# A change to a kernel

A Trainium2 kernel in raw Bass. Each change is traced through the code before it is run; then its result is given, and at the end why.

## The inputs

From the reference program:

~~~python
D_MODEL = 1024
BATCH = 1
SEQ = 1024
DEPTH = 2
CHUNK = 64
QBLOCK = 128
PLE_DIM = 256
EPS = 1e-6
NEG_INF = -1e30
MLA_HEADS = 8
MLA_NOPE = 64
MLA_ROPE = 32
MLA_V = 64
MLA_Q_LORA = 384
MLA_KV_LORA = 256
ROPE_THETA = 10000.0
CHK_HEADS = 8
CHK_DIM = 64
LEFT_CHUNKS = 8
REL_CLIP = 256
FOX_HEADS = 16
FOX_DIM = 64
MLA_WIDTH = MLA_HEADS * MLA_V
CHK_WIDTH = CHK_HEADS * CHK_DIM
FOX_WIDTH = FOX_HEADS * FOX_DIM
AB_SIZES = (MLA_Q_LORA, MLA_KV_LORA, MLA_ROPE, MLA_WIDTH, CHK_WIDTH, CHK_WIDTH, CHK_WIDTH, CHK_WIDTH)
AB_IN = sum(AB_SIZES)
FOX_SIZES = (FOX_WIDTH, FOX_WIDTH, FOX_WIDTH, FOX_WIDTH, FOX_HEADS)
FOX_IN = sum(FOX_SIZES)
N_AB = (DEPTH + 1) // 2
N_FOX = DEPTH // 2
kernel_name = 'hybrid_mla_chunkrel_fox_trunk'
_drawn_inputs = setup_inputs
def setup_inputs(seed: int = 0) -> dict:
    key = jax.random.key(seed)
    ks = jax.random.split(key, 24)
    def nrm(k, shape, scale):
        return jax.random.normal(k, shape, jnp.float32) * scale
    def gain(k, shape):
        return 1.0 + nrm(k, shape, 0.05)
    offsets = jax.random.randint(ks[2], (BATCH, 1), 0, 4096, dtype=jnp.int32)
    positions = offsets + jnp.arange(SEQ, dtype=jnp.int32)[None, :]
    return {
        'x': nrm(ks[0], (BATCH, SEQ, D_MODEL), 1.0),
        'p': nrm(ks[1], (DEPTH, BATCH, SEQ, PLE_DIM), 1.0),
        'positions': positions,
        'norm_g': gain(ks[3], (DEPTH, D_MODEL)),
        'ab_w_in': nrm(ks[4], (N_AB, D_MODEL, AB_IN), D_MODEL ** -0.5),
        'mla_q_norm': gain(ks[5], (N_AB, MLA_Q_LORA)),
        'mla_w_uq': nrm(ks[6], (N_AB, MLA_Q_LORA, MLA_HEADS * (MLA_NOPE + MLA_ROPE)), MLA_Q_LORA ** -0.5),
        'mla_kv_norm': gain(ks[7], (N_AB, MLA_KV_LORA)),
        'mla_w_ukv': nrm(ks[8], (N_AB, MLA_KV_LORA, MLA_HEADS * (MLA_NOPE + MLA_V)), MLA_KV_LORA ** -0.5),
        'mla_q_gain': gain(ks[9], (N_AB, MLA_NOPE + MLA_ROPE)),
        'mla_k_gain': gain(ks[10], (N_AB, MLA_NOPE + MLA_ROPE)),
        'chk_q_gain': gain(ks[11], (N_AB, CHK_DIM)),
        'chk_k_gain': gain(ks[12], (N_AB, CHK_DIM)),
        'chk_rel_bias': nrm(ks[13], (N_AB, CHK_HEADS, 2 * REL_CLIP + 1), 0.1),
        'ab_w_out': nrm(ks[14], (N_AB, MLA_WIDTH + CHK_WIDTH, D_MODEL), (MLA_WIDTH + CHK_WIDTH) ** -0.5),
        'fox_w_in': nrm(ks[15], (N_FOX, D_MODEL, FOX_IN), D_MODEL ** -0.5),
        'fox_b_f': 2.0 + nrm(ks[16], (N_FOX, FOX_HEADS), 0.1),
        'fox_q_gain': gain(ks[17], (N_FOX, FOX_DIM)),
        'fox_k_gain': gain(ks[18], (N_FOX, FOX_DIM)),
        'fox_w_out': nrm(ks[19], (N_FOX, FOX_WIDTH, D_MODEL), FOX_WIDTH ** -0.5),
        'pe_w': nrm(ks[20], (DEPTH, PLE_DIM, D_MODEL), PLE_DIM ** -0.5),
        'pe_gate_norm': gain(ks[21], (DEPTH, D_MODEL)),
        'pe_gate_w': nrm(ks[22], (DEPTH, D_MODEL, D_MODEL), D_MODEL ** -0.5),
    }
def setup_inputs(seed=0):
    import zlib
    import numpy as np
    out = dict(_drawn_inputs(seed))
    spreads = {}
    factors = {'norm_g': 3.229,
     'mla_q_norm': 8.0,
     'mla_kv_norm': 8.0,
     'mla_q_gain': 8.0,
     'mla_k_gain': 8.0,
     'chk_q_gain': 8.0,
     'chk_k_gain': 8.0,
     'chk_rel_bias': 8.0,
     'fox_b_f': 16.186,
     'fox_q_gain': 7.658,
     'fox_k_gain': 7.649,
     'pe_gate_norm': 23.195}
    for name, (base, spread) in spreads.items():
        noise = np.random.default_rng([zlib.crc32(name.encode()), seed]).standard_normal(out[name].shape)
        drawn = base * np.exp(spread * noise) if base else spread * noise
        out[name] = __import__('jax').numpy.asarray(drawn.astype(out[name].dtype))
    for name, factor in factors.items():
        out[name] = (out[name] * factor).astype(out[name].dtype)
    return out
~~~

## The kernel

This version passes the check below. Parts that the changes do not touch are left out, as marked.

~~~python
from contextlib import ExitStack
import numpy as np
import concourse.bass as bass
from concourse import mybir
F32 = mybir.dt.float32
F32R = mybir.dt.float32r
BF16 = mybir.dt.bfloat16
I32 = mybir.dt.int32
ALU = mybir.AluOpType
ACT = mybir.ActivationFunctionType
AX_X = mybir.AxisListType.X
AX_XY = mybir.AxisListType.XY
P = 128
D = 1024
S = 1024
KD = D // P
ST = S // P
HALF = 512
# ... lines 19 to 24 left out
NOPE, ROPE, VDIM = 64, 32, 64
QK = NOPE + ROPE
MROWS = QK + 8
QLORA, KVLORA = 384, 256
# ... lines 29 to 33 left out
CLIP = 256
FH = 16
# ... lines 36 to 42 left out
def wait(eng, sem, value):
    if isinstance(value, int) and value <= 0:
        return
    eng.wait_ge(sem, value)
def build(nc, x, p, positions, norm_g, ab_w_in, mla_q_norm, mla_w_uq, mla_kv_norm, mla_w_ukv,
# ... lines 48 to 51 left out
    def dram(name, shape):
        return nc.dram_tensor(name, shape, F32, kind="Internal").ap()
    s_h = dram("s_h", [ST, P, D])
    s_q = dram("s_q", [2, FH, 64, S])
    s_k = dram("s_k", [2, FH, 64, S])
    s_v = dram("s_v", [FH, P, ST, P])
    s_g = dram("s_g", [FH, 64, S])
    s_mq = dram("s_mq", [2, HEADS, QK, S])
    s_mk = dram("s_mk", [2, HEADS, QK, S])
    f_q = dram("f_q", [2, FH, 64, S])
    f_k = dram("f_k", [2, FH, 64, S])
    f_v = dram("f_v", [FH, P, ST, P])
    f_g = dram("f_g", [FH, 64, S])
    s_cum = dram("s_cum", [FH, 3, S])
    s_rel = dram("s_rel", [HEADS, 768])
# ... lines 67 to 72 stand in the diff
            self.stack, self.tag, self.numbers = stack, tag, []
        def sb(self, name, shape, dt=F32):
            return self.stack.enter_context(nc.sbuf_tensor(f"{self.tag}_{name}", shape, dt))
        def ps(self, name, shape, dt=F32):
            return self.stack.enter_context(nc.psum_tensor(f"{self.tag}_{name}", shape, dt))
        def sem(self, name):
            handle = self.stack.enter_context(nc.semaphore(f"{self.tag}_{name}"))
            self.numbers.append(handle.num)
            return handle
# ... lines 82 to 87 left out
    G = Space(top, "g")
    a_hi = G.sb("a_hi", [P, KD, S], F32R)
    a_lo = G.sb("a_lo", [P, KD, S], F32R)
    ident = G.sb("ident", [P, P])
    gcol = G.sb("gcol", [P, 6])
    b_f = G.sb("b_f", [FH, 1])
# ... lines 94 to 111 left out
        for dst, src in pairs:
# ... lines 113 to 115 left out
    tail_stored = G.sem("tail_stored")
    TAIL = 2
# ... lines 118 to 121 left out
        def __init__(self, sp, cap, table, early=0, ready=0):
# ... lines 123 to 187 left out
    def stage_ab():
        with ExitStack() as st:
# ... lines 190 to 237 left out
            rows_made = sp.sem("rows_made")
            x_sq, x_inv, x_root, x_made = sp.sem("x_sq"), sp.sem("x_inv"), sp.sem("x_root"), sp.sem("x_made")
            summed = sp.sem("summed")
            squared, inverted, rooted, scaled = (sp.sem(n) for n in ("squared", "inverted", "rooted", "scaled"))
# ... lines 242 to 267 left out
            NU = len(units)
# ... lines 269 to 347 left out
            def v_of(u):
                both = acc[:, banks[u][0]:banks[u][-1] + 1, :].rearrange("q b n -> q (b n)")
# ... lines 350 to 357 left out
            with nc.Block() as block:
                @block.sync
                def _(sync):
                    def load_x(t):
                        sync.dma_start(xr[:, t % 4, :], x[0, t * P:(t + 1) * P, :]).then_inc(x_in[t % 4], 16)
                    def store(o, dst, src, dst_lo=None, src_lo=None):
# ... lines 364 to 367 left out
                        sync.dma_start(dst, src).then_inc(stored[o % 4] if o < outs - TAIL else tail_stored, 16)
# ... lines 369 to 444 left out
                    for n in range(4):
                        sync.wait_ge(stored[n], 16 * sum(stores[n:outs - TAIL:4]))
                @block.scalar
                def _(act):
                    act.dma_start(g_norm[:], norm_g[0:1, :].to_broadcast([P, D])).then_inc(gain_in, 16)
                    act.dma_start(g_lat[:, 0:QLORA], mla_q_norm[0:1, :].to_broadcast([P, QLORA])).then_inc(lat_in, 16)
# ... lines 451 to 541 left out
                def _(pool):
# ... lines 543 to 553 left out
                    pool.dma_start(m_ones.rearrange("r (t n) -> r t n", n=CHUNK),
                                   ones_of[0:3, :].unsqueeze(1).to_broadcast([3, S // CHUNK, CHUNK])).then_inc(rows_stored, 16)
# ... lines 556 to 561 left out
                    for rows, cols in ((slice(0, CHUNK), slice(BAND - CHUNK, BAND)), (slice(CHUNK, P), slice(0, CHUNK))):
                        pool.dma_start(s_bias[:, rows, cols].rearrange("h q n -> q h n"),
                                       far_off[rows, :].unsqueeze(1).to_broadcast([CHUNK, HEADS, CHUNK])).then_inc(skewed, 16)
                    pool.wait_ge(skewed, 16 * (HEADS + 2))
                @block.tensor
                def _(pe):
# ... lines 568 to 571 left out
                    def x_turn(t):
                        pe.wait_ge(x_made, t + 1)
                        for i in range(2):
                            j = jobs_at["xt", t] + i
                            tp_ready(j)
                            for k in range(4):
                                last = nc.tensor.transpose(tp[:, j % 2, k * P:(k + 1) * P],
                                                           xr[:, t % 4, (4 * i + k) * P:(4 * i + k + 1) * P], ident[:])
                            last.then_inc(turned, 1)
                    def turn(u):
# ... lines 582 to 592 left out
                        for i, group in enumerate(blocks):
                            j = jobs_at["t", u] + i
                            tp_ready(j)
                            for m, (src, rows) in enumerate(group):
                                last = nc.tensor.transpose(tp[0:rows, j % 2, m * P:(m + 1) * P], src, ident[:])
                            last.then_inc(turned, 1)
                    def tokens(dst, c, t, m_hi, m_lo, n0, n, ready=None):
                        kt = table[c][0]
                        w_hi, w_lo = wt.halves(c)
                        for k in range(kt):
                            if ready:
                                ready(k)
                            for a, w in ((m_hi, w_hi), (m_hi, w_lo), (m_lo, w_hi)):
                                last = nc.tensor.matmul(dst, a[:, k, t * P:(t + 1) * P], w[:, k, n0:n0 + n],
# ... lines 607 to 609 left out
                    def unit(u, part):
# ... lines 611 to 617 left out
                        if kind == "lq":
# ... lines 619 to 622 left out
                            last = tokens(dst[:, 0:QLORA], c, n, a_hi, a_lo, 0, QLORA, ready if n == 0 else None)
                        elif kind == "lk":
                            last = tokens(dst[:, 0:KVLORA + ROPE], c, n, a_hi, a_lo, 0, KVLORA + ROPE)
                        elif kind == "qk":
                            last = tokens(dst[:, part * 256:(part + 1) * 256], c, 2 * n + part, a_hi, a_lo, 0, 256)
                            if part == 0:
                                return
                        elif kind == "mq":
                            if n == 0:
                                pe.wait_ge(tp_lo, splits)
                            for i in range(2):
                                last = tokens(acc[:, banks[u][i], 0:384], c, n, l_hi[:, 0:3], l_lo[:, 0:3], 384 * i, 384)
                        elif kind == "mk":
                            for i in range(2):
                                last = tokens(acc[:, banks[u][i], :], c, n, l_hi[:, 3:5], l_lo[:, 3:5], HALF * i, HALF)
                        elif kind == "v":
                            last = tokens(dst[:, 0:256], c, n, a_hi, a_lo, 0, 256)
                        else:
                            w_hi, w_lo = wt.halves(c)
                            block, cols = slice(n // 2 * P, (n // 2 + 1) * P), slice(n % 2 * HALF, (n % 2 + 1) * HALF)
                            for k in range(KD):
                                for w, a in ((w_hi, a_hi), (w_hi, a_lo), (w_lo, a_hi)):
                                    last = nc.tensor.matmul(dst, w[:, k, block], a[:, k, cols],
                                                            start=(k == 0 and w is w_hi and a is a_hi),
                                                            stop=(k == KD - 1 and w is w_lo))
                        last.then_inc(summed, 1)
# ... lines 649 to 678 left out
                def _(dve):
# ... lines 680 to 684 left out
                    def x_norm(t):
                        dve.wait_ge(x_sq, t + 1)
                        link(nc.vector.tensor_scalar(x_ss[:, 1, t:t + 1], x_ss[:, 0, t:t + 1], 1.0 / D, EPS, ALU.mult, ALU.add))
                        nc.vector.reciprocal(x_ss[:, 2, t:t + 1], x_ss[:, 1, t:t + 1]).then_inc(x_inv, 1)
# ... lines 689 to 691 left out
                        nc.vector.scalar_tensor_tensor(out=xr[:, t % 4, :], in0=xr[:, t % 4, :], scalar=x_ss[:, 3, t:t + 1],
                                                       in1=g_norm[:], op0=ALU.mult, op1=ALU.mult).then_inc(x_made, 1)
# ... lines 694 to 717 left out
                    def evacuate(u):
# ... lines 719 to 752 left out
                        nc.vector.reciprocal(inv[:, r, 0:w], ms[:, r, 0:w]).then_inc(inverted, 1)
# ... lines 754 to 771 left out
                        elif kind == "mq":
# ... lines 773 to 783 left out
                            nc.vector.tensor_tensor(part, t1[:, 0].rearrange("q (h n) -> q h n", h=8),
                                                    t1[:, 1].rearrange("q (h n) -> q h n", h=8), ALU.add).then_inc(scaled, 1)
                        else:
                            by_two = root[:, r, :].rearrange("q (b h) -> q b h", b=2).unsqueeze(3)
                            heads = row.rearrange("q (h n) -> q h n", h=8)
# ... lines 789 to 795 left out
                    def bias_row():
                        dve.wait_ge(rel_in, 16)
                        far = 639 - CLIP
# ... lines 799 to 828 left out
                    def columns():
# ... lines 830 to 833 left out
                        nc.vector.tensor_scalar(gcol[0:QK, MLA_Q:MLA_Q + 1], gcol[0:QK, MLA_Q:MLA_Q + 1], float(QK) ** -0.5,
                                                None, ALU.mult).then_inc(scaled_cols, 1)
                    def sines():
                        dve.wait_ge(sined, 1)
                        for j in range(2):
# ... lines 839 to 841 left out
                            for a, sign in ((0, -1.0), (1, 1.0)):
                                last = nc.vector.scalar_tensor_tensor(
# ... lines 844 to 863 left out
                    nc.vector.tensor_scalar(rows_of[:, 1, :].rearrange("r (t n) -> r t n", t=ST).bitcast(F32R), diagonal, NEG,
                                            None, ALU.mult).then_inc(rows_made, 1)
# ... lines 866 to 891 left out
    def stage_attention(tag, kinds, q_of, k_of, v_of, g_of, extra_of, pre_value, w_next, nth, sums):
        NT = ST
        NU = NT // 2
        heads = len(kinds)
        NPAIR = heads // 2
        TILES = NT * heads
        LAST = NU * (heads - 1)
# ... lines 899 to 904 left out
        def turned(s):
            js = list(range(lowest(s), s % NT + 1))
# ... lines 907 to 914 left out
        for hd in range(1, heads):
            counts[hd % 2] += 16 * QK_LOADS[kinds[hd]]
            qk_at[hd] = counts[hd % 2]
        def in_banks(row, s):
            n = (s % NT + 1 - lowest(s)) * P
            many = 1 if n <= HALF else 2
            return row.rearrange("q (c n) -> q c n", c=2)[:, 0:many, 0:n // many]
        def in_pieces(row, s):
            n = (s % NT + 1 - lowest(s)) * P
            return row[:, 0:n].rearrange("q (c n) -> q c n", c=1 if n <= HALF else 2)
        def in_units(rows):
            return rows.rearrange("q (u n) -> q u n", u=NU)
# ... lines 927 to 933 stand in the diff
            extra = None if fox else sp.sb("extra", [P, 2, BAND])
            shade = sp.sb("shade", [P, S]) if fox else None
            v = sp.sb("v", [P, 2, ST, P], F32R)
            gate = sp.sb("gate", [P, 2, S])
            gi = sp.sb("gi", [P, S])
            o = sp.sb("o", [P, 2, S])
# ... lines 940 to 947 stand in the diff
            in_qk = [sp.sem("in_qk0"), sp.sem("in_qk1")]
            in_v = [sp.sem("in_v0"), sp.sem("in_v1")]
            in_g = [sp.sem("in_g0"), sp.sem("in_g1")]
            in_x = [sp.sem("in_x0"), sp.sem("in_x1")]
            shaded = sp.sem("shaded")
            scored, maxed, exped = sp.sem("scored"), sp.sem("maxed"), sp.sem("exped")
            pieces_turned = sp.sem("pieces_turned")
# ... lines 955 to 960 stand in the diff
            last_gi, last_gated, last_hi = sp.sem("last_gi"), sp.sem("last_gated"), sp.sem("last_hi")
            with nc.Block() as block:
                @block.sync
                def _(sync):
                    def load_v(hd):
                        b = hd % 2
                        wait(sync, pv_done, NU * (hd - 1))
                        sync.dma_start(v[:, b].bitcast(F32), v_of(hd)).then_inc(in_v[b], 16)
                    def load_extra(hd):
                        b = hd % 2
                        if hd >= first_chk + 2:
# ... lines 972 to 978 stand in the diff
                        b = uu // NU % 2
# ... lines 980 to 989 stand in the diff
                        if kinds[hd] == "chk":
                            load_extra(hd)
# ... lines 992 to 997 stand in the diff
                        if hd % 2 == 0 and hd > 0:
# ... lines 999 to 1004 stand in the diff
                def _(pe):
                    def score(s):
                        hd, t = divmod(s, NT)
                        b, lo = hd % 2, lowest(s)
                        mla = kinds[hd] == "mla"
                        if s == 0:
                            pe.wait_ge(pre_qk, pre_value)
                        elif t == 0:
                            pe.wait_ge(in_qk[b], qk_at[hd])
                        if s >= 2:
                            pe.wait_ge(maxed if biased[s - 2] else exped, s - 1)
                        rows = slice(t * P, (t + 1) * P)
# ... lines 1017 to 1022 left out
                        for m, (a, kk, r) in enumerate(terms):
                            for c in range(dst.shape[1]):
                                keys = slice(lo * P + c * w, lo * P + (c + 1) * w)
# ... lines 1026 to 1028 left out
                    def turn_p(s):
                        lo = lowest(s)
                        pe.wait_ge(exped, s + 1)
                        for n, js in enumerate(turned(s)):
                            g = piece(s) + n
                            wait(pe, pt_lo_done, g - 1)
                            for m, j in enumerate(js):
                                last = nc.tensor.transpose(turn[:, g % 2, m, :], prob[:, s % 3, (j - lo) * P:(j - lo + 1) * P],
# ... lines 1037 to 1049 stand in the diff
                        pe.wait_ge(pt_lo_done, piece(2 * uu + 2))
                        if u == 0:
                            pe.wait_ge(in_v[b], 16 * (hd // 2 + 1))
                        lo0, lo1 = lowest(2 * uu), lowest(2 * uu + 1)
# ... lines 1054 to 1056 left out
                        for m, (j, part) in enumerate(terms):
                            if (m >= cut) != part_of:
                                continue
                            cols = slice(P, 2 * P) if j == 2 * u + 1 else slice(0, P) if j < lo1 else slice(0, 2 * P)
                            ins = nc.tensor.matmul(pv[:, uu % 2, 0, cols], v[:, b, j, :], part[:, u % 2, j - lo0, cols],
# ... lines 1062 to 1074 left out
                    def first_unit():
                        pe.wait_ge(exped, TILES)
                        pe.wait_ge(out_lo, NPAIR - 1)
                        pe.wait_ge(last_lo, 1)
                        for t in range(2):
                            dst, rows = sums[:, 0, t * 256:(t + 1) * 256], slice(t * P, (t + 1) * P)
                            for k in range(KD):
                                pe.wait_ge(part_lo, k // 2 + 1)
                                _, w_hi, w_lo = first_parts(k // 2)
                                cols = slice(k % 2 * 256, (k % 2 + 1) * 256)
                                for m, w in ((a_hi, w_hi), (a_hi, w_lo), (a_lo, w_hi)):
                                    last = nc.tensor.matmul(dst, m[:, k, rows], w[:, cols], start=(k == 0 and m is a_hi and w is w_hi),
                                                            stop=(k == KD - 1 and m is a_lo))
                        last.then_inc(first_summed, 1)
                    first_unit()
                @block.scalar
                def _(act):
# ... lines 1092 to 1104 stand in the diff
                            g = piece(s) + n
                            act.wait_ge(pieces_turned, g + 1)
                            wait(act, pv_done, u - 1)
                            at = js[0] - lowest(2 * u)
# ... lines 1109 to 1123 stand in the diff
                    def give_last(u):
                        cols = slice(2 * u * P, 2 * (u + 1) * P)
                        act.wait_ge(last_gated, u + 1)
                        nc.scalar.activation(a_hi[:, NPAIR - 1, cols], o[:, (NPAIR - 1) % 2, cols], ACT.Copy).then_inc(last_hi, 1)
                    for s in range(TILES + 6):
                        if 0 <= s - 2 < TILES:
                            evacuate(s - 2)
                        if s >= 6 and s % 2 == 0:
                            take_pv((s - 6) // 2)
# ... lines 1133 to 1139 stand in the diff
                        if s == TILES + 5:
                            give_last(NU - 1)
                        part = s - TILES - 1
                        if 0 <= part < W_READY:
                            raw, hi, _ = first_parts(part)
                            act.wait_ge(pre_w, 16 * nth)
                            nc.scalar.activation(hi, raw, ACT.Copy).then_inc(part_hi, 1)
                @block.vector
                def _(dve):
                    def row_max(s):
                        hd, t = divmod(s, NT)
                        b = hd % 2
# ... lines 1152 to 1154 left out
                        if biased[s]:
                            wait(dve, pieces_turned, piece(s - 2) if s >= 3 else 0)
                            wait(dve, exped, s - 3)
                            if fox:
                                bias = shade[:, S - n:S]
# ... lines 1160 to 1163 left out
                            if is_chk[s] and t == 0:
                                dve.wait_ge(in_x[b], 16 * ((hd - first_chk) // 2 + 1))
                            nc.vector.tensor_tensor_reduce(out=in_pieces(prob[:, s % 3, :], s),
                                                           in0=in_banks(scores[:, t % 2, :], s),
                                                           in1=in_pieces(bias, s), scale=-1.0, scalar=BIG,
                                                           op0=ALU.add, op1=ALU.min, accum_out=r).then_inc(maxed, 1)
                            return
                        if s >= 4:
# ... lines 1172 to 1180 stand in the diff
                            g = piece(s) + n
                            dve.wait_ge(pt_hi_done, g + 1)
                            at = js[0] - lowest(2 * u)
                            where = (slice(None), u % 2, slice(at, at + len(js)), slice((s % 2) * P, (s % 2 + 1) * P))
                            nc.vector.tensor_tensor(pt_lo[where], turn[:, g % 2, 0:len(js), :], pt_hi[where].bitcast(F32),
                                                    ALU.subtract).then_inc(pt_lo_done, 1)
                    def take_o(uu):
                        m, u = NPAIR - 1, uu % NU
                        cols = slice(2 * u * P, 2 * (u + 1) * P)
                        dve.wait_ge(taken, uu + 1)
                        if u == 0:
                            wait(dve, out_lo, m - 1)
                        nc.vector.tensor_tensor(o[64:P, m % 2, cols], pv[64:P, uu % 2, 0, :], far[64:P, u, 0, :], ALU.add)\
                            .then_inc(last_o, 1)
                    def gate_last(u):
                        m, cols = NPAIR - 1, slice(2 * u * P, 2 * (u + 1) * P)
# ... lines 1197 to 1207 stand in the diff
                    def give_last(u):
                        m, cols = NPAIR - 1, slice(2 * u * P, 2 * (u + 1) * P)
# ... lines 1210 to 1215 stand in the diff
                        if s >= 3 and s % 2 == 1 and s - 2 < TILES:
                            invert((s - 3) // 2)
                        if 0 <= s - 2 < TILES:
                            evacuate(s - 2)
                        if s % 2 == 0 and (s - 6) // 2 >= LAST:
# ... lines 1221 to 1227 left out
                        if s % 2 == 1 and LAST <= (s - 7) // 2 < LAST + NU - 1:
                            gate_last((s - 7) // 2 % NU)
                        if s % 2 == 0 and LAST <= (s - 8) // 2 < LAST + NU - 1:
                            give_last((s - 8) // 2 % NU)
                        if s == TILES + 4:
                            gate_last(NU - 1)
                        if s == TILES + 5:
                            give_last(NU - 1)
# ... lines 1236 to 1241 stand in the diff
                        pool.affine_select(out=last, in_=last, compare_op=ALU.is_ge, fill=NEG, base=0,
                                           pattern=[[-1, P]], channel_multiplier=1).then_inc(shaded, 1)
                        pool.memset(shade[:, 0:S - P], 0.0).then_inc(shaded, 1)
                    def join(uu):
# ... lines 1246 to 1280 stand in the diff
        with ExitStack() as st:
            sp = Space(st, tag)
            w_fox = fox_w_in[0]
            KP = PLE // P
# ... lines 1285 to 1290 left out
            if more:
                table += [cols(w_fox, 256 * n) for n in range(8)]
                table += [(KD, 256 + FH, [((0, 0), w_fox[:, 2048:2304]), ((0, 256), w_fox[:, 4096:4096 + FH])])]
# ... lines 1294 to 1299 left out
            p_hi = sp.sb("p_hi", [P, KP, S], F32R)
# ... lines 1301 to 1322 left out
            added, gate_done, gated, e_added = (sp.sem(n) for n in ("added", "gate_done", "gated", "e_added"))
            n_sq, n_inv, n_root, n_made = (sp.sem(n) for n in ("n_sq", "n_inv", "n_root", "n_made"))
            squared, inverted, rooted, scaled = (sp.sem(n) for n in ("squared", "inverted", "rooted", "scaled"))
# ... lines 1326 to 1338 left out
            NU = len(units)
# ... lines 1340 to 1433 left out
            with nc.Block() as block:
                @block.sync
                def _(sync):
# ... lines 1437 to 1439 left out
                    def store(o, dst, src, dst_lo=None, src_lo=None):
# ... lines 1441 to 1444 left out
                        sync.dma_start(dst, src).then_inc(stored[o % 4] if o < outs - TAIL else tail_stored, 16)
# ... lines 1446 to 1448 left out
                    for what, n in steps:
                        if what == ("w2" if n else "w") and n + 1 < NCH:
                            wt.load(sync, n + 1)
                        if what == "w" and n == 0:
# ... lines 1453 to 1457 left out
                            if more:
                                sync.dma_start(g_norm[:, 1, :], norm_g[1:2, :].to_broadcast([P, D])).then_inc(gain_in, 16)
# ... lines 1460 to 1496 left out
                    for n in range(4):
                        sync.wait_ge(kept[n], 16 if more else 64)
                        wait(sync, stored[n], 16 * sum(stores[n:max(0, outs - TAIL):4]))
# ... lines 1500 to 1502 left out
                def _(act):
                    def slot_free(o):
                        wait(act, stored[o % 4], 16 * sum(stores[o % 4:o:4]))
                    def norm(m):
                        which, n = m // 4, m % 4
                        act.wait_ge(e_added if which else added, 12 + n + 1)
                        for tt in range(2):
                            t = 2 * n + tt
                            nc.scalar.activation(sq[:].bitcast(BF16)[:, tt * D:(tt + 1) * D], h[:, t, :], ACT.Square,
                                                 accum_out=n_ss[:, 0, which * ST + t:which * ST + t + 1]).then_inc(n_sq, 1)
# ... lines 1513 to 1516 left out
                    def split(j, dst, src):
                        act.wait_ge(turned, j + 1)
                        nc.scalar.activation(dst, src, ACT.Copy).then_inc(tp_hi, 1)
                    def evacuate(u):
# ... lines 1521 to 1523 left out
                        wait(act, summed, summed_at(u))
                        src = acc[:, u % 4, :]
                        if kind == "e":
                            g = u - NO
                            wait(act, e_added, g - 1)
                            nc.scalar.activation(gt[:, g % 2, :], src, ACT.Sigmoid).then_inc(gate_done, 1)
                        elif kind == "qk":
                            e = norm_at[u]
                            nc.scalar.activation(sq[:, 0:HALF], src, ACT.Square).then_inc(squared, 1)
                            act.wait_ge(inverted, e + 1)
                            nc.scalar.activation(root[:, e % 4, :], inv[:, e % 4, :], ACT.Sqrt).then_inc(rooted, 1)
                        else:
                            o = outs_at["e", u]
                            slot_free(o)
                            if c == V0:
                                nc.scalar.activation(f_tok[:, t, :], src[:, 256:256 + FH], ACT.Copy).then_inc(f_copied, 1)
                            if kind == "v":
                                nc.scalar.activation(small_of_v(staged[:, o % 4, :], False).bitcast(F32R),
                                                     src[:, 0:256].rearrange("q (c b n) -> q c b n", c=2, b=2),
                                                     ACT.Copy).then_inc(out_made, 1)
# ... lines 1544 to 1598 left out
                def _(pe):
# ... lines 1600 to 1603 left out
                    def norm_turn(n):
                        pe.wait_ge(n_made, n + 1)
                        for i in range(2):
                            j = jobs_at["nt", n] + i
                            tp_ready(j)
                            for k in range(4):
                                last = nc.tensor.transpose(tp[:, j % 2, k * P:(k + 1) * P],
                                                           ub[:, n % 4, (4 * i + k) * P:(4 * i + k + 1) * P], ident[:])
                            last.then_inc(turned, 1)
                    def p_turn(n):
# ... lines 1614 to 1617 left out
                        for k in range(KP):
                            for tt in range(2):
                                last = nc.tensor.transpose(tp[:, j % 2, (2 * k + tt) * P:(2 * k + tt + 1) * P],
                                                           pr[:, 2 * n + tt, k * P:(k + 1) * P], ident[:])
                        last.then_inc(turned, 1)
                    def turn(u):
# ... lines 1624 to 1627 left out
                        for hp in range(2):
                            for tt in range(2):
                                last = nc.tensor.transpose(tp[:, j % 2, (2 * hp + tt) * P:(2 * hp + tt + 1) * P],
                                                           rows[:, tt, hp * P:(hp + 1) * P], ident[:])
                        last.then_inc(turned, 1)
                    def f_turn():
                        pe.wait_ge(f_copied, ST)
                        for i in range(2):
                            j = jobs_at["f", 0] + i
                            tp_ready(j)
                            for t in range(4):
                                last = nc.tensor.transpose(tp[0:FH, j % 2, t * P:(t + 1) * P], f_tok[:, 4 * i + t, :], ident[:])
                            last.then_inc(turned, 1)
# ... lines 1641 to 1837 left out
    def part(src, at=0):
# ... lines 1839 to 1871 left out
~~~

## The check

Each version is built for the chip and then run in the instruction-level simulator with its race detector on. The run must end, and the outputs must be finite and agree with the reference within bounds. A version can fail by a data race, a semaphore race, a deadlock, NaN or inf, wrong values, a read of memory that it has not written, or a refusal by the build. The simulator fills memory that was never written with NaN and refuses most reads of bytes that still belong to an earlier tile.

## Change 1, to the kernel above

~~~diff
--- before.py
+++ after.py
@@ -67,6 +67,7 @@
     s_rep = dram("s_rep", [HEADS, P, 768])
     m_chunk = dram("m_chunk", [2, ST, S])
     m_ones = dram("m_ones", [3, S])
+    s_inv = dram("s_inv", [FH, S])
     s_bias = dram("s_bias", [HEADS, P, BAND])
     class Space:
         def __init__(self, stack, tag):
@@ -927,7 +928,9 @@
         with ExitStack() as st:
             sp = Space(st, tag)
             q, k, qx, kx = (qk_area[:, :, n, :] for n in range(4))
-            both = sp.sb("both", [P, 4, 2, 2 * P])
+            both = sp.sb("both", [P, 4, 2 * P])
+            inv_rows = sp.sb("inv_rows", [NT, 2, P])
+            inv_all = sp.sb("inv_all", [P, S])
             across = sp.sb("across", [P, 4, 2 * P])
             far = sp.sb("far", [P, NU, 2, 2 * P])
             prob = sp.sb("prob", [P, 3, S])
@@ -940,8 +943,8 @@
             pt_hi = area[:, 8 * S:12 * S].rearrange("q (u j n) -> q u j n", u=2, j=S // P)
             pt_lo = sp.sb("pt_lo", [P, 2, S // P, 2 * P], F32R)
             neg_max = sp.sb("neg_max", [P, 4])
-            total = sp.sb("total", [P, 4, 2])
-            inverse = sp.sb("inverse", [P, 4, 2])
+            total = sp.sb("total", [P, 2, NT])
+            inverse = sp.sb("inverse", [P, 2, P])
             scores = sums.rearrange("q (a b) n -> q a (b n)", a=2)
             turn = sp.ps("turn", [P, 2, 4, P])
             pv = sp.ps("pv", [P, 2, 2, 2 * P])
@@ -955,6 +958,8 @@
             pt_hi_done, pt_lo_done = sp.sem("pt_hi_done"), sp.sem("pt_lo_done")
             inverted, spread, pv_done = sp.sem("inverted"), sp.sem("spread"), sp.sem("pv_done")
             moved = [sp.sem(f"moved{n}") for n in range(4)]
+            inv_turned, rows_made = sp.sem("inv_turned"), sp.sem("rows_made")
+            inv_out, inv_in = sp.sem("inv_out"), sp.sem("inv_in")
             taken, joined, gi_done, last_o = sp.sem("taken"), sp.sem("joined"), sp.sem("gi_done"), sp.sem("last_o")
             gated, out_hi, out_lo = sp.sem("gated"), sp.sem("out_hi"), sp.sem("out_lo")
             part_hi, part_lo, last_lo, first_summed = (sp.sem(n) for n in ("part_hi", "part_lo", "last_lo", "first_summed"))
@@ -972,7 +977,7 @@
                             sync.wait_ge(maxed, NT * (hd - 1))
                         sync.dma_start(extra[:, b, :], extra_of(hd)).then_inc(in_x[b], 16)
                     def load_gate(m):
-                        wait(sync, gi_done, 2 * NU * (m - 1))
+                        wait(sync, gi_done, m - 1)
                         sync.dma_start(gate[:, m % 2, :], g_of(m)).then_inc(in_g[m % 2], 16)
                     sync.wait_ge(tail_stored, 16 * TAIL * nth)
                     def move(uu):
@@ -980,10 +985,24 @@
                         r, other = slice(64 * b, 64 * b + 64), slice(64 - 64 * b, P - 64 * b)
                         sync.wait_ge(taken, uu + 1)
                         wait(sync, joined, uu - 3)
-                        sync.dma_start(across[r, uu % 4, :], both[other, uu % 4, 0, :]).then_inc(moved[uu % 4], 16)
+                        sync.dma_start(across[r, uu % 4, :], both[other, uu % 4, :]).then_inc(moved[uu % 4], 16)
+                    def store_inverse(hd):
+                        sync.wait_ge(rows_made, hd + 1)
+                        sync.dma_start(s_inv[hd].rearrange("(t q) -> t q", q=P), inv_rows[:, hd % 2, :]).then_inc(inv_out, 16)
+                    def spread_inverse(hd):
+                        b, m = hd % 2, hd // 2
+                        sync.wait_ge(inv_out, 16 * (hd + 1))
+                        src = s_inv[hd:hd + 1].rearrange("o (u n) -> o u n", u=NU).to_broadcast([64, NU, 2 * P])
+                        if hd == heads - 2:
+                            sync.dma_start(far[0:64, :, 1, :], src).then_inc(inv_in, 16)
+                            return
+                        wait(sync, gi_done, m)
+                        sync.dma_start(in_units(inv_all[64 * b:64 * b + 64, :]), src).then_inc(inv_in, 16)
                     for hd in range(heads):
                         if hd > 1:
                             move(NU * (hd - 2))
+                        if hd > 2:
+                            spread_inverse(hd - 3)
                         if hd > 0:
                             wait(sync, scored, NT * (hd - 1))
                             load_qk(sync, kinds[hd], hd % 2, q_of(hd), k_of(hd), extra_of(hd) if fox else None, in_qk[hd % 2])
@@ -992,6 +1011,7 @@
                         if hd > 1:
                             for u in range(1, NU):
                                 move(NU * (hd - 2) + u)
+                            store_inverse(hd - 2)
                         load_v(hd)
                         if hd == 1:
                             load_gate(0)
@@ -999,6 +1019,10 @@
                             load_gate(hd // 2)
                     for u in range(NU):
                         move(LAST - NU + u)
+                        if u == 0:
+                            spread_inverse(heads - 3)
+                    store_inverse(heads - 2)
+                    spread_inverse(heads - 2)
                     sync.dma_start(w_raw[:, 0:KD * 256].rearrange("q (k n) -> q k n", k=KD),
                                    w_next[:, 0:256].rearrange("(k q) n -> q k n", q=P)).then_inc(pre_w, 16)
                 @block.tensor
@@ -1037,13 +1061,19 @@
                                                            ident[:])
                             last.then_inc(pieces_turned, 1)
                     def spread_sums(uu):
+                        hd, u = divmod(uu, NU)
                         wait(pe, taken, uu - 1)
+                        wait(pe, rows_made, (uu - 1) // NU if uu - 1 < LAST else 0)
                         wait(pe, last_o, uu - 1 - LAST)
-                        pe.wait_ge(inverted, uu + 1)
-                        for i in range(2):
-                            last = nc.tensor.transpose(pv[:, uu % 2, 1, i * P:(i + 1) * P],
-                                                       inverse[:, uu % 4, i:i + 1].to_broadcast([P, P]), ident[:])
-                        last.then_inc(spread, 1)
+                        if uu >= LAST:
+                            pe.wait_ge(inverted, hd + u + 1)
+                            for i in range(2):
+                                last = nc.tensor.transpose(pv[:, uu % 2, 1, i * P:(i + 1) * P],
+                                                           inverse[:, hd % 2, 2 * u + i:2 * u + i + 1].to_broadcast([P, P]), ident[:])
+                            last.then_inc(spread, 1)
+                        elif u == NU - 1:
+                            pe.wait_ge(inverted, hd + 1)
+                            nc.tensor.transpose(pv[:, uu % 2, 1, 0:P], inverse[:, hd % 2, :], ident[:]).then_inc(inv_turned, 1)
                     def times_v(uu, part_of):
                         hd, u = divmod(uu, NU)
                         b = hd % 2
@@ -1092,13 +1122,15 @@
                     def exp(s):
                         t = s % NT
                         act.wait_ge(maxed, s + 1)
+                        if t == 0:
+                            wait(act, inverted, s // NT - 1)
                         if not biased[s]:
                             wait(act, pieces_turned, piece(s - 2) if s >= 3 else 0)
                         p = in_pieces(prob[:, s % 3, :], s)
                         src = p if biased[s] else in_banks(scores[:, t % 2, :], s)
                         nc.scalar.activation(p, src, ACT.Exp, bias=neg_max[:, s % 4:s % 4 + 1],
                                              scale=-1.0 if biased[s] else 1.0,
-                                             accum_out=total[:, s // 2 % 4, s % 2:s % 2 + 1]).then_inc(exped, 1)
+                                             accum_out=total[:, s // NT % 2, t:t + 1]).then_inc(exped, 1)
                     def evacuate(s):
                         u = s // 2
                         for n, js in enumerate(turned(s)):
@@ -1109,15 +1141,18 @@
                             nc.scalar.activation(pt_hi[:, u % 2, at:at + len(js), (s % 2) * P:(s % 2 + 1) * P],
                                                  turn[:, g % 2, 0:len(js), :], ACT.Copy).then_inc(pt_hi_done, 1)
                     def take_pv(uu):
+                        hd, u = divmod(uu, NU)
                         act.wait_ge(pv_done, uu + 1)
-                        act.wait_ge(spread, uu + 1)
                         if uu >= LAST:
-                            dst, src = far[64:P, uu % NU], pv[0:64, uu % 2]
-                        else:
-                            wait(act, gi_done, uu - 3)
-                            wait(act, joined, uu - 3)
-                            dst, src = both[:, uu % 4], pv[:, uu % 2]
-                        nc.scalar.activation(dst, src, ACT.Copy).then_inc(taken, 1)
+                            act.wait_ge(spread, u + 1)
+                            nc.scalar.activation(far[64:P, u], pv[0:64, uu % 2], ACT.Copy).then_inc(taken, 1)
+                            return
+                        wait(act, joined, uu - 3)
+                        nc.scalar.activation(both[:, uu % 4], pv[:, uu % 2, 0], ACT.Copy).then_inc(taken, 1)
+                        if u == NU - 1:
+                            act.wait_ge(inv_turned, hd + 1)
+                            wait(act, inv_out, 16 * (hd - 1))
+                            nc.scalar.activation(inv_rows[:, hd % 2, :], pv[0:NT, uu % 2, 1, 0:P], ACT.Copy).then_inc(rows_made, 1)
                     def give(m):
                         act.wait_ge(gated, m + 1)
                         nc.scalar.activation(a_hi[:, m, :], o[:, m % 2, :], ACT.Copy).then_inc(out_hi, 1)
@@ -1133,7 +1168,7 @@
                         if s < TILES:
                             exp(s)
                         m = s // (2 * NT) - 1
-                        if s % (2 * NT) == 11 and 0 <= m < NPAIR - 1:
+                        if s % (2 * NT) == 14 and 0 <= m < NPAIR - 1:
                             give(m)
                         if s % 2 == 0 and LAST <= (s - 8) // 2 < LAST + NU - 1:
                             give_last((s - 8) // 2 % NU)
@@ -1172,9 +1207,15 @@
                             dve.wait_ge(exped, s - 3)
                         nc.vector.tensor_reduce(r, in_banks(scores[:, t % 2, :], s), AX_XY, ALU.max, negate=True).then_inc(maxed, 1)
                     def invert(uu):
+                        hd, u = divmod(uu, NU)
+                        tiles = slice(0, NT)
+                        if uu >= LAST:
+                            tiles = slice(2 * u, 2 * u + 2)
+                        elif u < NU - 1:
+                            return
                         dve.wait_ge(exped, 2 * uu + 2)
-                        wait(dve, spread, uu - 3)
-                        nc.vector.reciprocal(inverse[:, uu % 4, :], total[:, uu % 4, :]).then_inc(inverted, 1)
+                        wait(dve, inv_turned, hd - 1)
+                        nc.vector.reciprocal(inverse[:, hd % 2, tiles], total[:, hd % 2, tiles]).then_inc(inverted, 1)
                     def evacuate(s):
                         u = s // 2
                         for n, js in enumerate(turned(s)):
@@ -1197,11 +1238,10 @@
                         if u == 0:
                             dve.wait_ge(in_g[m % 2], 16 * (m // 2 + 1))
                             wait(dve, gated, m)
-                        nc.vector.tensor_tensor(gi[64:P, cols], gate[64:P, m % 2, cols], far[64:P, u, 1, :], ALU.mult)\
-                            .then_inc(last_gi, 1)
+                        dve.wait_ge(inv_in, 16 * (heads - 1))
+                        nc.vector.tensor_tensor(gi[:, cols], gate[:, m % 2, cols], far[:, u, 1, :], ALU.mult).then_inc(last_gi, 1)
                         dve.wait_ge(last_gi, u + 1)
                         dve.wait_ge(last_o, u + 1)
-                        dve.wait_ge(gi_done, LAST - NU + u + 1)
                         dve.wait_ge(joined, LAST - NU + u + 1)
                         nc.vector.tensor_tensor(o[:, m % 2, cols], o[:, m % 2, cols], gi[:, cols], ALU.mult)\
                             .then_inc(last_gated, 1)
@@ -1210,6 +1250,7 @@
                         dve.wait_ge(last_hi, u + 1)
                         nc.vector.tensor_tensor(a_lo[:, m, cols], o[:, m % 2, cols], a_hi[:, m, cols].bitcast(F32), ALU.subtract)\
                             .then_inc(last_lo, 1)
+                    nc.vector.memset(inverse[:], 0.0)
                     for s in range(TILES + 6):
                         if s < TILES:
                             row_max(s)
@@ -1236,6 +1277,7 @@
                 @block.gpsimd
                 def _(pool):
                     if fox:
+                        pool.wait_ge(tail_stored, 16 * TAIL * nth)
                         last = shade[:, S - P:S]
                         pool.memset(last, 0.0).then_inc(shaded, 1)
                         pool.wait_ge(shaded, 1)
@@ -1246,35 +1288,30 @@
                         hd, u = divmod(uu, NU)
                         b, m = hd % 2, hd // 2
                         r, cols = slice(64 * b, 64 * b + 64), slice(2 * u * P, 2 * (u + 1) * P)
-                        if uu % (2 * NU) == 0:
-                            pool.wait_ge(in_g[m % 2], 16 * (m // 2 + 1))
-                            wait(pool, out_lo, m - 1)
-                            wait(pool, gated, m)
-                        if uu % (2 * NU) == 4:
-                            wait(pool, out_lo, m)
-                        pool.wait_ge(taken, uu + 1)
-                        nc.gpsimd.tensor_tensor(gi[r, cols], gate[r, m % 2, cols], both[r, uu % 4, 1, :], ALU.mult)\
-                            .then_inc(gi_done, 1)
                         pool.wait_ge(moved[uu % 4], 16 * (uu // 4 + 1))
-                        nc.gpsimd.tensor_tensor(o[r, m % 2, cols], both[r, uu % 4, 0, :], across[r, uu % 4, :], ALU.add)\
+                        nc.gpsimd.tensor_tensor(o[r, m % 2, cols], both[r, uu % 4, :], across[r, uu % 4, :], ALU.add)\
                             .then_inc(joined, 1)
-                    def gate_pair(m):
-                        pool.wait_ge(joined, 2 * NU * (m + 1))
-                        pool.wait_ge(gi_done, 2 * NU * (m + 1))
+                    def gate_pair(m, so_far):
+                        pool.wait_ge(joined, so_far)
+                        pool.wait_ge(in_g[m % 2], 16 * (m // 2 + 1))
+                        pool.wait_ge(inv_in, 32 * (m + 1))
+                        nc.gpsimd.tensor_tensor(gi[:], gate[:, m % 2, :], inv_all[:], ALU.mult).then_inc(gi_done, 1)
+                        pool.wait_ge(gi_done, m + 1)
                         nc.gpsimd.tensor_tensor(o[:, m % 2, :], o[:, m % 2, :], gi[:], ALU.mult).then_inc(gated, 1)
-                    def small_parts(m):
+                        pool.wait_ge(gated, m + 1)
+                    def small_parts(m, so_far):
+                        pool.wait_ge(joined, so_far)
                         pool.wait_ge(out_hi, m + 1)
-                        pool.wait_ge(joined, 2 * NU * (m + 1) + 4)
-                        pool.wait_ge(gi_done, 2 * NU * (m + 1) + 4)
                         nc.gpsimd.tensor_tensor(a_lo[:, m, :], o[:, m % 2, :], a_hi[:, m, :].bitcast(F32), ALU.subtract).then_inc(out_lo, 1)
+                        pool.wait_ge(out_lo, m + 1)
                     for uu in range(LAST):
                         m, n = divmod(uu, 2 * NU)
                         join(uu)
-                        if n == 3 and m > 0:
-                            small_parts(m - 1)
-                        if n == 2 * NU - 1:
-                            gate_pair(m)
-                    assert LAST % (2 * NU) == NU
+                        if n == 2 and m > 0:
+                            gate_pair(m - 1, uu + 1)
+                        if n == 5 and m > 0:
+                            small_parts(m - 1, uu + 1)
+                    small_parts(NPAIR - 2, LAST)
             sp.end()
     def stage_oe(tag, layer, w_out, residual, sums):
         more = layer == 0
~~~

### Trace

1. Diff inventory, in order.
   - `s_inv` is a new DRAM tensor [FH, S].
   - `both` loses a dimension; `inv_rows` [8,2,128] and `inv_all` [P,S] are added.
   - `total` becomes [P,2,8] and `inverse` [P,2,128].
   - New semaphores: `inv_turned`, `rows_made`, `inv_out`, `inv_in`.
   - `load_gate` waits `gi_done` m-1, which now counts pairs.
   - Sync gains `store_inverse` and `spread_inverse`.
   - `spread_sums` makes one transpose per head, except in the last head.
   - `exp` waits `inverted` and writes the new `total` layout.
   - `take_pv` copies pv half 0, and once per head the rows, except in the last head.
   - `give` moves from phase 11 to 14.
   - `invert` runs per head; `gate_last` covers all partitions; `inverse` gets a memset on DVE.
   - The pool waits `tail_stored` before `shade`; `join` loses its gi product; `gate_pair` and `small_parts` move.

2. Constants: NT=8 and NU=4. With heads=16, NPAIR=8, TILES=128 and LAST=60.

3. Space and shapes. `both` loses 4096 bytes a partition; `inv_all` adds 4096, `inv_rows` 1024, `inverse` 992 and `total` 32. Growth is 2048 bytes; the total cannot be formed. The store is [8,128] to [8,128]; the spread is [64,4,256] both sides. The pool touches SBUF only. `pv[0:NT, uu % 2, 1, 0:P]` is a [8,128] PSUM read on ACT, which is legal.

4. Are the transposed bytes written? `inverse[:, hd % 2, :]` has 128 columns, of which 8 are computed; `nc.vector.memset(inverse[:], 0.0)` fills the rest at the head of the DVE queue. Its completion precedes `inverted` through the later DVE instructions and the exped/maxed chain. Out row t is the inverse of tile t, so `pv[0:NT]` is the right slice. Whether the memset's address overlaps a tail store's source depends on hidden allocation. The pool received a `tail_stored` wait and this memset did not; that stays open.

5. `total` and `inverse` reuse. Head 2 writes `total` slot 0; `wait(act, inverted, s // NT - 1)` asks 1, head 0's reciprocal. Head 15 asks 14, head 13's. `invert` asks `inv_turned` hd-1, so head 2 waits for head 0's transpose. In the last head, PE asks 15+u+1, and 15 whole-head reciprocals plus u+1 match.

6. `inv_rows` and `inv_out`. Head 2's copy asks `inv_out` 16, store 0. Store 1 cannot supply that count early: sync runs spread(0), which waits 16, at hd=3 before store(1) at the end of hd=3. Spread(hd) waits 16*(hd+1) before the next store. At the tail, spread(13) waits 224, then store(14). This semaphore is clean.

7. Deadlock check. Spread(2m) waits `gi_done` m, from gate_pair(m-1) after join(8m+2). Move(8m+2) was issued at hd=2m+2, and the spread sits at hd=2m+3. load_gate(m) waits m-1, needing join(8m-6) and spreads through 2m-3, both issued earlier. give(m) at ACT step 16m+30 needs join(8m+10), whose take_pv is at step 16m+26. small_parts(m) follows join(8m+13), needing the take_pv at step 16m+32, after the give. At the tail, give(6) at 126 needs gate_pair(6) after join(58), taken at 122. No cycle appears.

8. PSUM bank of `pv`. Each slot is 2*256*4 = 2 KiB, one bank. The rows copy of head hd reads slot 1 after `taken` has been incremented. The next PE use of slot 1 is uu=4hd+5, which asks rows_made (4hd+4)//4 = hd+1; closed for hd up to 13. For hd=14, uu=61: `if uu - 1 < LAST else 0` gives 60<60 false, so that wait vanishes. `taken` 60 comes before the rows copy, and `inverted` 17 needs only exped 124, from exp(123), also before it. An order could come from an earlier PE wait on exped 125 or more, since exp(124) follows take_pv(59) and its rows copy on ACT. The PE loop is left out, so this collision is possible but undecided.

9. Does ACT read pv half 0 before the transpose is done? `pv_done` covers it if `spread_sums` precedes `times_v`; its `taken` wait suggests so, but the call order is left out.

10. `inv_in`, which all spreads share. gate_pair(m) waits 32*(m+1). For m=0 it is 32, heads 0 and 1; spread(2) first does `wait(sync, gi_done, m)` with 1, after gate_pair(0) has passed its wait. A middle trip, m=3: 128 from heads 0 to 7; spread(8) waits gi_done 4, so it cannot contribute. For m=6: 224 from heads 0 to 13. The next spread is 14, and `if hd == heads - 2` issues its DMA and returns before the `gi_done` wait.

11. Can spread(14) run before gate_pair(6) passes its wait of 224? Spread(14) needs `inv_out` 240, `rows_made` 15, `taken` 60. take_pv(59) needs `joined` 56, and move(59) also needs 56. gate_pair(6) stands after join(58). ACT reaches take_pv(59) at s=124, before give(6) at s=126 waits `gated` 7. DVE's invert(59) is at s=121, before gate_last at s=127. No printed wait asks for `gi_done` 7 or for `inv_in` 224 on the way.

12. Is spread(13) complete when spread(14) is issued? Spread(13) is issued after move(56); then come move(57) to move(59), store(14) and spread(14). Sync never waits `inv_in`. The Trainium skill's DMA page says completion is not FIFO per issuing engine and that two DMAs in flight on one semaphore let a later one fill an earlier one's count. So 224 can be reached with part of head 14's 16 while head 13's data is still landing in `inv_all[64:128]`. The pool would then read those bytes while the DMA writes them. DVE's own wait of 240 is the full total and is sound.

13. Remaining places. In `gate_last`, far[0:64,:,1] comes from spread(14), and far[64:P,u] from take_pv, seen through take_o's `taken` wait; `gated` 7 protects gi. In `join`, dropping `taken` is covered by `moved`, whose DMA waited for it. The `o` slots are reused only after `out_lo` of the pair two earlier, on the pool's own order. These hold.

14. Weighing. The shared `inv_in` at the last pair is a wait that another increment can meet, independent of hidden lines; all earlier pairs are guarded by `gi_done` and only the early return skips it. The lost `rows_made` wait at uu=61 and the memset's address rank below, as both rest on unseen lines. Forecast: the race detector objects to the wait of 224 on `inv_in`, a semaphore race.

Verdict before the run: it fails with a semaphore race (chance of passing: 24 in 100).

### Result

The version passed the check. It also gave the right result on a Trainium2 chip.

## Why change 1 passed

A near version failed with a data race:

~~~text
RaceCondition: Single-core race (core 0)
WRITE(fox_shade) without proper synchronization with prior op READ(m_pr) that updates g_tail_stored to 48, but this WRITE only waited on g_tail_stored >= 32. The prior op is SDMA packets on HWDGE queue of SP (qSPDynamicHW) engines 0,1,2,3,4,5,6,7,8,9,10,11,12,13,14,15 (#566 on engine 0).
Prior Instruction I-10235 :  SP DMACopy wait:S[m_out_made]>=79 out=[dt.float32@f_g_set+917504:[[1024, 128], [1, 512]]] in=[dt.float32@m_pr_set+1024:[[2048, 128], [1, 512]]] queue=qSPDynamicHW mode=Copy oob_is_err=True cce_op=AluOpType.bypass single_packet=False ant_dge_precooked=True  update:S[g_tail_stored]+=16
[cut]
~~~

From that version to this one:

~~~diff
--- before.py
+++ after.py
@@ -1278,4 +1278,5 @@
                 def _(pool):
                     if fox:
+                        pool.wait_ge(tail_stored, 16 * TAIL * nth)
                         last = shade[:, S - P:S]
                         pool.memset(last, 0.0).then_inc(shaded, 1)
~~~

The likeliest break was at stage entry. `pool.memset(last, 0.0)` waits for nothing else printed before it, so it can run while the previous stage's tail stores still read SBUF.

In the near version the message names the pair: WRITE(fox_shade) against the SP DMA that reads m_pr and raises `tail_stored` to 48, with only 32 waited for. The added `pool.wait_ge(tail_stored, 16 * TAIL * nth)` closes it. With `TAIL = 2` and nth likely 2 for this stage, it asks 64, both tail stores in full. The rule comes from the message: an engine's overwrite must be ordered after the read's completion.

The first kernel passed without that wait. Likely `shade` then lay off the stored bytes: `both` shrinks by 4096 bytes a partition while `inv_rows` and `inv_all` add 5120, moving later buffers by 1024. Addresses are not printed.

The other exposed point, `inv_in`, is guarded by `wait(sync, gi_done, m)` for every head from 2 to 13. At the end spread(14) skips that wait, and between it and spread(13) stand three moves and store(14) with its full `inv_out` count of 240. The pool is covered by its own order: gate_pair(6) follows join(57) and join(58), which wait for the full counts of move(57) and move(58), both issued after spread(13). The run reported nothing there.

The trace in hindsight. Step 14 went wrong, resting on step 12: "So 224 can be reached with part of head 14's 16". The DMA page warns of that in general, but step 12 is wrong to apply it here. Step 14 turned it into a checker verdict without a checker rule.

Step 12 left out the joins ahead of gate_pair(6). By the DMA page spread(13) and move(57), each with 64 rows, run on all 16 engines, and move(57)'s strongly ordered increments land after spread(13)'s earlier writes on each of them. Join(57) waits for that full count, so head 13's data has landed before the pool asks for 224.

Step 4 saw the pool's `tail_stored` wait but used it only to suspect DVE's memset. It never asked what `shade` would overwrite without it, though the 1024-byte shift is countable from the printed buffers. Step 8's suspicion at uu=61 and the DVE memset were not reported by the run.

To carry over. When buffers declared before an unguarded first write in a stage change size, check whether it now lands on bytes that the previous stage's last DMAs read, and if so that its engine waits, itself or behind another engine's wait, for those reads in full. Before taking a possible early count from two DMAs on one semaphore for a checker error, check whether the waiting engine's earlier waits already cover the first DMA, as join(57)'s did here.
